# Gated linear recurrence and banded attention, then a product-key GELU expert layer

A Trainium2 kernel in raw Bass, and a series of changes to it. Each change is traced through the code, then its result is given.

The sync engine streams weight tiles into two slots, the scalar engine writes a rounded part and GpSimd or the vector engine the remainder, and the tensor engine forms each product with these weights from three matmuls over these parts. A projection stage feeds a recurrence over 16 chunks, with a running `state` in four slots, and a banded attention with sinks. Product keys then select the gates, which are built as one-hot products in the eight banks of `ps`, drained into `piece` and stored to `gates_dram`. The expert stage runs 32 groups of four tiles: `period` on the sync and scalar engines, `group` and `add_up` on the vector engine, `u_group` and `v_group` on the tensor engine. Buffers sit at fixed offsets and are reused by hand, and counting semaphores alone order the engines.

## The inputs

The reference program's inputs, by name, type and shape:

~~~text
x: float32 [1, 512, 1024]
meta_tokens: float32 [16, 1024]
mix_norm_g: float32 [1, 1024]
w_in: float32 [1, 1024, 4864]
b_gate: float32 [1, 2048]
hg_lb_logits: float32 [2, 512]
hg_norm_g: float32 [1, 512]
attn_sinks: float32 [1, 8]
w_branch_hg: float32 [1, 512, 1024]
w_branch_attn: float32 [1, 512, 1024]
w_out: float32 [1, 1024, 1024]
ffn_norm_g: float32 [1, 1024]
peer_w_q: float32 [1, 1024, 2048]
peer_subkeys: float32 [1, 8, 2, 128, 128]
peer_u: float32 [1, 16384, 1024]
peer_v: float32 [1, 16384, 1024]
final_norm_g: float32 [1024]
~~~

## The kernel

This version passes the check below. Parts that the changes do not touch are left out, as marked.

~~~python
from contextlib import ExitStack
import concourse.bass as bass
from concourse import mybir
F32 = mybir.dt.float32
F32R = mybir.dt.float32r
U32 = mybir.dt.uint32
ALU = mybir.AluOpType
ACT = mybir.ActivationFunctionType
AX_X = mybir.AxisListType.X
P = 128
D = 1024
DC = D // P
TOK = 512
TT = TOK // P
META = 16
LEN = META + TOK
EPS = 1e-6
HH = 4
CH = 32
HALF = CH // 2
NCH = TOK // CH
NBLK = LEN // HALF
TINY = 1e-37
AQ = 8
HD = 64
BAND = 2 * P
KEYS = BAND + META
HIDDEN = -1e30
RH = 8
RS = 2 * RH
NK = 128
TOP = 16
PAIRS = [TOP // (a + 1) for a in range(TOP)]
STARTS = [sum(PAIRS[:a]) for a in range(TOP)]
CAND = sum(PAIRS)
LOWEST = -3.0e38
Z_META = 10
Z_REST = 12
N_Z = Z_META + Z_REST
N_GATE = 16
T_GATE = N_Z
T_BRANCH = T_GATE + N_GATE
T_OUT = T_BRANCH + DC
T_KEYS = T_OUT + DC
T_WQ = T_KEYS + 2
N_TILES = T_WQ + RS
GRP = 4
NGRP = NK // GRP
GT = 64
NPIECE = TOK // GT
BATCH = 16
SPLIT = (("hi", "hi"), ("hi", "lo"), ("lo", "hi"))
def need(eng, semaphore, value):
    if not (isinstance(value, int) and value <= 0):
        eng.wait_ge(semaphore, value)
class Chain:
    def __init__(self, eng, sem):
        self.eng, self.sem, self.count = eng, sem, 0
    def done(self, ins):
        ins.then_inc(self.sem, 1)
        self.count += 1
        self.eng.wait_ge(self.sem, self.count)
def build(nc, xT, x, params, sinks, final_g, wstream, uT, v, gates_dram, out):
    ctx = ExitStack()
    with ctx:
        BASE = 16512
        def at(name, shape, dt, offset):
            return nc.alloc_sbuf_tensor_at(name, shape, dt, offset=BASE + offset)
        def sem(name):
            return ctx.enter_context(nc.semaphore(name))
# ... lines 71 to 94 left out
        q_z, og_z, aq_z = zr[:, 0:4], zr[:, 4:8], zr[:, 8:12]
        gates = at("gates", [P, N_GATE, TOK], F32, G0)
        raw = at("raw", [P, 2, D], F32, RING)
        w = {k: at("w" + k, [P, 2, D], F32R, RING + 8192 + i * 8192) for i, k in enumerate(("hi", "lo"))}
# ... lines 99 to 101 left out
        kk = at("kk", [P, HH, LEN], F32, E)
        qi = at("qi", [P, HH, TOK], F32, E + 8448)
        knat = at("knat", [P, TT, 512], F32, A)
        vnat = at("vnat", [P, TT, 512], F32, A + 8192)
        kmeta = at("kmeta", [META, 512], F32, A + 16384)
        vmeta = at("vmeta", [META, 512], F32, A + 18432)
        avnat = at("avnat", [P, TT, P], F32, A + 20480)
        avmeta = at("avmeta", [META, P], F32, A + 22528)
        atsc = at("atsc", [P, 2, KEYS + 8], F32, A + 23040)
        atp = at("atp", [P, 2, KEYS + 8], F32, A + 25280)
        atpT = at("atpT", [P, 2, BAND], F32, A + 27520)
        atpTm = at("atpTm", [META, 2, P], F32, A + 29568)
        state = at("state", [P, 4, 512], F32, X)
        within = at("within", [P, 2, HH, P], F32, X + 8192)
        osq = at("osq", [P, HH, TOK], F32, X + 12288)
        o_hg = at("o_hg", [P, HH, TOK], F32, B)
        orstd = at("orstd", [P, HH, TOK], F32, B + 8192)
        ohg = {k: at("ohg" + k, [P, HH, TOK], F32R, Z + i * 8192) for i, k in enumerate(("hi", "lo"))}
        oat = {k: at("oat" + k, [P, 4, TOK], F32R, E + i * 8192) for i, k in enumerate(("hi", "lo"))}
        m = {k: at("m" + k, [P, DC, TOK], F32R, A + i * 16384) for i, k in enumerate(("hi", "lo"))}
        mtmp = at("mtmp", [P, 2, 2, TOK], F32, B)
        acc = at("acc", [P, TT, D], F32, Z + Z_META * LEN * 4 + 8192)
        ynat = at("ynat", [P, TT, D], F32, E)
        ysq = at("ysq", [P, 2, D], F32, A)
        hT = {k: at("hT" + k, [P, DC, TOK], F32R, G0 + i * 16384) for i, k in enumerate(("hi", "lo"))}
        keys = {k: at("keys" + k, [P, RS, NK], F32R, E + 16384 + i * 8192) for i, k in enumerate(("hi", "lo"))}
        q2 = {k: at("q2" + k, [P, 2, TOK], F32R, A + i * 4096) for i, k in enumerate(("hi", "lo"))}
        score = at("score", [P, 2, TT, NK], F32, A + 8192)
        scut = at("scut", [P, 2, TT, NK], F32, A + 12288)
        top_v = at("top_v", [P, TT, RS, TOP], F32, A + 16384)
        top_i = at("top_i", [P, TT, RS, TOP], U32, A + 20480)
        top_f = at("top_f", [P, TT, RS, TOP], F32, A + 24576)
        step_f = at("step_f", [P, TT, RS, TOP], F32, A + 28672)
        cand = at("cand", [P, TT * RH, CAND], F32, A + 32768)
        ccut = at("ccut", [P, TT * RH, CAND], F32, A + 39168)
        best = at("best", [P, TT, RH, TOP], F32, E)
        pos_u = at("pos_u", [P, TT * RH, TOP], U32, E + 2048)
        pos = at("pos", [P, TT, RH, TOP], F32, E + 4096)
        gate = at("gate", [P, TT, RH, TOP], F32, E + 6144)
        tot = at("tot", [P, 2, TT * RH], F32, E + 8192)
        ei = at("ei", [P, TT, RH, TOP], F32, E + 8448)
        ej = at("ej", [P, TT, RH, TOP], F32, E + 10496)
        posb = at("posb", [P, TT, RH, TOP], F32, E + 12544)
        tmp_i = at("tmp_i", [P, TT, RH, TOP], F32, A + 47616)
        tmp_j = at("tmp_j", [P, TT, RH, TOP], F32, A + 45568)
        cols = at("cols", [P, 3, TOK], F32, E + 40960)
        hot_i = at("hot_i", [P, 2, BATCH, NK], F32, E + 0)
        hot_g = at("hot_g", [P, 2, BATCH, NK], F32, E + 16384)
        hot_j = at("hot_j", [P, BATCH, NK], F32, E + 32768)
        piece = at("piece", [P, 2, NK, GT], F32, A)
        vw = {k: at("vw" + k, [P, GRP, D], F32R, A + i * 16384) for i, k in enumerate(("hi", "lo"))}
        act_w = {k: at("aw" + k, [P, 2, GRP, TOK], F32R, A + 32768 + i * 16384) for i, k in enumerate(("hi", "lo"))}
        gelu = at("gelu", [P, 2, TOK], F32, A + 65536)
        prod = at("prod", [P, 2, TOK], F32, A + 69632)
        uraw = at("uraw", [P, 2, D], F32, RING)
        uw = {k: at("uw" + k, [P, 2, D], F32R, RING + 8192 + i * 8192) for i, k in enumerate(("hi", "lo"))}
        vraw = at("vraw", [P, GRP, D], F32, E)
        gmat = at("gmat", [P, 2, NPIECE, GRP, GT], F32, E + 16384)
        fin_g = at("fin_g", [P, D], F32, E)
        fin_o = at("fin_o", [P, TT, D], F32, A)
        ps = ctx.enter_context(nc.psum_tensor("ps", [P, 8, 512], F32))
# ... lines 163 to 169 left out
        S = {n: sem(n) for n in names.split()}
        w_in, g_store, u_in, gm_in = ([sem(f"{n}{k}") for k in range(2)] for n in ("w_in", "g_store", "u_in", "gm_in"))
        block = ctx.enter_context(nc.Block())
        def key_step(c, a):
            return step_f[:].rearrange("p t (h c) a -> p t h c a", c=2)[:, :, :, c, a:a + 1].to_broadcast([P, TT, RH, TOP])
        @block.sync
        def _(sp):
            sp.dma_start(xt[:], xT).then_inc(S["xt_in"], 16)
            sp.dma_start(par[:], params).then_inc(S["par_in"], 16)
            sp.dma_start(sink[:], sinks.to_broadcast([P, AQ])).then_inc(S["par_in"], 16)
            for k in range(2):
                sp.dma_start(raw[:, k, :], wstream[k]).then_inc(w_in[k], 16)
# ... lines 182 to 189 left out
            for c in range(NPIECE):
                sp.wait_ge(S["g_out"], (c + 1) * GT // 4)
                sp.dma_start(gates_dram[:, c].rearrange("g j r -> j g r"),
                             piece[:, c % 2].rearrange("p (g i) t -> p g (i t)", i=GRP)).then_inc(g_store[c % 2], 16)
            for k in range(2):
                sp.wait_ge(g_store[k], 16 * NPIECE // 2)
            sp.wait_ge(S["g_mm"], TOK // 4)
            sp.dma_start(gmat[:, 0], gates_dram[0].rearrange("c j r -> j c r")).then_inc(gm_in[0], 16)
            for n in (2, 3):
                sp.wait_ge(S["u_lo"], n - 1)
                sp.dma_start(uraw[:, n % 2, :], uT[n]).then_inc(u_in[n % 2], 16)
            def period(g, s, more=True):
                if more:
                    for b in range(GRP):
                        sp.wait_ge(S["u_lo"], g * GRP + (GRP + b - 1))
                        sp.dma_start(uraw[:, b % 2, :], uT[bass.ds(g * GRP + (GRP + b), 1)]
                                     .rearrange("o p d -> p (o d)")).then_inc(u_in[b % 2], 16)
                        if b == 1:
                            need(sp, S["prod_ok"], g * GRP)
                            sp.dma_start(gmat[:, 1 - s], gates_dram[bass.ds(g + 1, 1)]
                                         .rearrange("o c j r -> j (o c) r")).then_inc(gm_in[1 - s], 16)
                need(sp, S["v_lo"], g * GRP)
                sp.dma_start(vraw[:], v[bass.ds(g * GRP, GRP)].rearrange("i j d -> j i d")).then_inc(S["v_in"], 16)
            period(0, 0)
            with sp.Fori(0, NGRP // 2 - 1, 1) as it:
                period(it * 2 + 1, 1)
                period(it * 2 + 2, 0)
            period(NGRP - 1, 1, more=False)
            sp.wait_ge(S["v_lo"], NGRP * GRP)
            sp.dma_start(fin_g[:], final_g.to_broadcast([P, D])).then_inc(S["fin_in"], 16)
            for tt in range(TT):
                sp.wait_ge(S["fin_ok"], tt + 1)
                sp.dma_start(out[tt * P:(tt + 1) * P, :], fin_o[:, tt, :]).then_inc(S["stored"], 16)
            sp.wait_ge(S["stored"], 16 * TT)
        @block.gpsimd
        def _(pool):
            chain = Chain(pool, poo)
            pool.memset(ones[:], 1.0)
            pool.memset(eps[:], EPS)
            pool.iota(iota[:], [[1, P]], base=0, channel_multiplier=0, allow_small_or_imprecise_dtypes=True)
            pool.memset(ident[:], 0.0)
            pool.memset(bandmask[:], 0.0)
            pool.memset(within[:], 0.0)
            chain.done(pool.memset(chunkmask[:], 1.0))
            chain.done(pool.affine_select(out=ident[:], in_=ident[:], compare_op=ALU.not_equal, fill=1.0,
                                          base=0, pattern=[[-1, P]], channel_multiplier=1))
            chain.done(pool.affine_select(out=bandmask[:, 0:P], in_=bandmask[:, 0:P], compare_op=ALU.is_gt,
                                          fill=HIDDEN, base=0, pattern=[[1, P]], channel_multiplier=-1))
            chain.done(pool.affine_select(out=bandmask[:, P:BAND], in_=bandmask[:, P:BAND], compare_op=ALU.is_ge,
                                          fill=HIDDEN, base=0, pattern=[[-1, P]], channel_multiplier=1))
            for r in range(P // CH):
                band = chunkmask[r * CH:(r + 1) * CH, :]
                chain.done(pool.affine_select(out=band, in_=band, compare_op=ALU.is_ge, fill=0.0,
                                              base=0, pattern=[[1, CH]], channel_multiplier=-1))
            pool.sem_inc(S["consts"], 1)
            def split_lo(n, k, dst):
                pool.wait_ge(S["w_hi"], n + 1)
                pool.tensor_tensor(dst["lo"], raw[:, k, :], dst["hi"].bitcast(F32), ALU.subtract).then_inc(S["w_lo"], 1)
            def slot(k):
                return {part: w[part][:, k, :] for part in w}
            with pool.Fori(0, T_KEYS // 2, 1) as it:
                for k in range(2):
                    split_lo(it * 2 + k, k, slot(k))
            for k in range(2):
                split_lo(T_KEYS + k, k, {p: keys[p][:, k * RH:(k + 1) * RH, :].rearrange("p r n -> p (r n)") for p in keys})
            with pool.Fori(T_WQ // 2, N_TILES // 2, 1) as it:
                for k in range(2):
                    split_lo(it * 2 + k, k, slot(k))
            pool.wait_ge(S["pos_ok"], 1)
            chain.done(pool.tensor_copy(ei[:], key_step(0, 0)))
            for a in range(1, TOP):
# ... lines 261 to 266 left out
            def weigh(it):
                for s in range(2):
                    n = it * 2 + s
                    pool.wait_ge(S["hotj_ok"], n + 1)
                    need(pool, S["g_mm"], it * 8 + (4 * s - 4))
                    pool.tensor_tensor(hot_g[:, s], hot_j[:],
                                       cols[:, 2, bass.ds(n * BATCH, BATCH)].unsqueeze(2).to_broadcast([P, BATCH, NK]),
                                       ALU.mult).then_inc(S["hotg_ok"], 1)
            pool.wait_ge(S["col_ok"], 3)
            weigh(0)
            with pool.Fori(1, TOK // BATCH // 2, 1) as it:
                weigh(it)
        def transposed_dst(n):
            if n < 4:
                return knat[:, n, :]
            if n < 8:
                return vnat[:, n - 4, :]
            return {8: kmeta[:], 9: vmeta[:], 10: avnat[:].rearrange("p t c -> p (t c)"), 11: avmeta[:]}[n]
        def transposed_src(n):
            dst = transposed_dst(n)
            return ps[0:dst.shape[0], 2 + n % 2, 0:dst.shape[1]]
        @block.scalar
        def _(act):
            def split_hi(n, k, dst=None):
                act.wait_ge(w_in[k], (n - k) * 8 + 16)
                if not isinstance(n, int) or n < T_KEYS:
                    need(act, S["w_used"], n - 1)
                elif n >= T_WQ:
                    act.wait_ge(S["w_used"], n - 3)
                act.activation(w["hi"][:, k, :] if dst is None else dst, raw[:, k, :], ACT.Copy).then_inc(S["w_hi"], 1)
            act.wait_ge(S["lb_max"], 1)
            act.activation(lbw[:, 3:5], lbw[:, 1:3], ACT.Exp).then_inc(S["lb_exp"], 1)
# ... lines 299 to 324 left out
            for tt in range(TT):
                act.wait_ge(S["o_mm"], (tt + 1) * P // CH)
                act.activation(o_hg[:, :, tt * P:(tt + 1) * P], ps[:, tt % 2, :].rearrange("p (h t) -> p h t", h=HH),
                               ACT.Copy).then_inc(S["o_out"], 1)
            act.wait_ge(S["o_out"], TT)
            act.activation(osq[:], o_hg[:], ACT.Square).then_inc(S["osq_ok"], 1)
            act.wait_ge(S["og_used"], 1)
            for h in range(HH):
# ... lines 333 to 335 left out
            def exponentials(n):
                s, lo = n % 2, P if n < AQ else 0
                act.wait_ge(S["amax"], n + 1)
                need(act, S["atr_mm"], n - 1)
                act.activation(atp[:, s, lo:KEYS + 1], atsc[:, s, lo:KEYS + 1], ACT.Exp, bias=atstat[:, 0, s:s + 1],
                               accum_out=atstat[:, 1, s:s + 1]).then_inc(S["aexp"], 1)
            def turned(n):
                s, lo = n % 2, P if n < AQ else 0
                act.wait_ge(S["atr_mm"], n + 1)
                need(act, S["apv_mm"], n - 1)
                act.activation(atpT[:, s, lo:BAND], ps[:, 4 + s, lo:BAND], ACT.Copy).then_inc(S["atr_out"], 1)
                act.activation(atpTm[:, s, :], ps[0:META, 4 + s, BAND:BAND + P], ACT.Copy).then_inc(S["atr_out"], 1)
# ... lines 348 to 384 left out
                    act.wait_ge(S["w_used"], T_KEYS + n + 1)
                    need(act, S["s_mm"], n - 1)
                    act.activation(q2["hi"][:, n % 2, :], ps[:, n % 2, :], ACT.Copy).then_inc(S["q_hi"], 1)
                    if T_WQ + n + 2 < N_TILES:
                        split_hi(T_WQ + n + 2, n % 2)
                if n >= 1:
                    act.wait_ge(S["s_mm"], n)
                    need(act, S["s_used"], n - 2)
                    act.activation(score[:, (n - 1) % 2], ps[:, 2 + (n - 1) % 2, :].rearrange("p (t n) -> p t n", t=TT),
                                   ACT.Copy).then_inc(S["s_out"], 1)
            act.wait_ge(S["soft"], 1)
            act.activation(gate[:], best[:], ACT.Exp).then_inc(S["soft_exp"], 1)
            with act.Fori(0, NPIECE // 2, 1) as it:
                for c in range(2):
                    for q in range(GT // 4):
                        act.wait_ge(S["g_mm"], it * (2 * GT // 4) + (c * (GT // 4) + q + 1))
                        if q == 0:
                            act.wait_ge(g_store[c], it * 16)
                        act.activation(piece[:, c, :, q * 4:q * 4 + 4].rearrange("p i t -> p t i"),
                                       ps[:, q % 8, :].rearrange("p (t i) -> p t i", t=4), ACT.Copy).then_inc(S["g_out"], 1)
            def u_split(n, k):
                act.wait_ge(u_in[k], (n - k) * 8 + 16)
                need(act, S["u_mm"], n - 1)
                act.activation(uw["hi"][:, k, :], uraw[:, k, :], ACT.Copy).then_inc(S["u_hi"], 1)
            def v_split(g, b):
                if b == 0:
                    act.wait_ge(S["v_in"], g * 16 + 16)
                    need(act, S["o2_mm"], g * 8)
                act.activation(vw["hi"][:, b, :], vraw[:, b, :], ACT.Copy).then_inc(S["v_hi"], 1)
            def period(g, s, more_u=True, first=False):
                for b in range(GRP):
                    n = g * GRP + b
                    if more_u or b < 2:
                        u_split(n + 2, b % 2)
                    act.wait_ge(S["u_mm"], n + 1)
                    need(act, S["prod_ok"], n - 1)
                    act.activation(gelu[:, b % 2, :], ps[:, b % 2, :], ACT.Gelu).then_inc(S["gelu_ok"], 1)
                    if not first:
                        v_split(g - 1, b)
                    act.wait_ge(S["prod_ok"], n + 1)
                    if b == 0:
                        need(act, S["o2_mm"], g * 8 - 8)
                    act.activation(act_w["hi"][:, s, b, :], prod[:, b % 2, :], ACT.Copy).then_inc(S["aw_hi"], 1)
            u_split(0, 0)
            u_split(1, 1)
            for k in range(2):
                act.wait_ge(g_store[k], 16 * NPIECE // 2)
            period(0, 0, first=True)
            with act.Fori(0, NGRP // 2 - 1, 1) as it:
                period(it * 2 + 1, 1)
                period(it * 2 + 2, 0)
            period(NGRP - 1, 1, more_u=False)
            for b in range(GRP):
                v_split(NGRP - 1, b)
            for tt in range(TT):
                act.wait_ge(S["o2_out"], NGRP * 8 - 8 + 2 * tt + 2)
                need(act, S["fss_ok"], tt)
                act.activation(gelu[:].rearrange("p s t -> p (s t)"), acc[:, tt, :], ACT.Square,
                               accum_out=rowstat[:, 0, tt:tt + 1]).then_inc(S["fss_ok"], 1)
            act.wait_ge(S["fss_ok"], TT)
            act.activation(rowstat[:, 1, :], rowstat[:, 0, :], ACT.Sqrt, bias=eps[:], scale=1.0 / D).then_inc(S["fsd_ok"], 1)
        @block.vector
        def _(dve):
# ... lines 448 to 460 left out
            for c in range(DC):
                dve.scalar_tensor_tensor(out=xt[:, c, :], in0=xt[:, c, :], scalar=mix_g[:, c:c + 1], in1=rstd[:],
                                         op0=ALU.mult, op1=ALU.mult).then_inc(S["yf_ok"], 1)
            for c in range(DC):
                dve.wait_ge(S["yhi_ok"], c + 1)
# ... lines 466 to 502 left out
            for h in range(HH):
                ends = decay[:, h, :].rearrange("p (b i) -> p b i", i=HALF)[:, :, HALF - 1]
                ins = dve.tensor_tensor(ecol[:, h, :], ends[:, 0:NBLK - 1:2], ends[:, 1:NBLK:2], ALU.mult)
            chain.done(ins)
            for h in range(HH):
                ins = dve.tensor_tensor(chunks(qi[:, h, :]), chunks(q_z[:, h, :]),
                                        ecol[:, h, :].unsqueeze(2).to_broadcast([P, NCH, CH]), ALU.mult)
            ins.then_inc(S["hg_ok"], 1)
            for n in range(0, 12, 2):
                dve.wait_ge(S["tr_mm"], n + 1)
                dve.tensor_copy(transposed_dst(n), transposed_src(n)).then_inc(S["tr_out_v"], 1)
            dve.wait_ge(S["upd_mm"], 1)
            dve.tensor_copy(state[:, 0, :], ps[:, 4, :]).then_inc(S["state_ok"], 1)
            for c in range(NCH):
                if c * CH % P == 0:
                    tt = c * CH // P
                    dve.wait_ge(S["wsc_mm"], tt + 1)
                    need(dve, S["o_mm"], (tt - 1) * P // CH)
                    for r in range(P // CH):
                        own = slice(r * CH, (r + 1) * CH)
                        ins = dve.tensor_tensor(within[own, tt % 2, :, own],
                                                ps[own, 6 + tt % 2, 0:HH * CH].rearrange("p (h t) -> p h t", h=HH),
                                                chunkmask[own].unsqueeze(1).to_broadcast([CH, HH, CH]), ALU.mult)
                    ins.then_inc(S["within_ok"], 1)
                if c < NCH - 1:
                    dve.wait_ge(S["upd_mm"], c + 2)
                    dve.wait_ge(S["state_ok"], c + 1)
                    need(dve, S["o_mm"], c - 2)
                    for h in range(HH):
                        head = slice(h * P, (h + 1) * P)
                        ins = dve.scalar_tensor_tensor(out=state[:, (c + 1) % 4, head], in0=state[:, c % 4, head],
                                                       scalar=ecol[:, h, c:c + 1], in1=ps[:, 4 + (c + 1) % 2, head],
                                                       op0=ALU.mult, op1=ALU.add)
                    ins.then_inc(S["state_ok"], 1)
            dve.wait_ge(S["og_sig"], 1)
            for h in range(HH):
                ins = dve.scalar_tensor_tensor(out=og_z[:, h, :], in0=og_z[:, h, :], scalar=hg_g[:, h:h + 1],
                                               in1=orstd[:, h, :], op0=ALU.mult, op1=ALU.mult)
            ins.then_inc(S["og_used"], 1)
            dve.wait_ge(S["og_used"], 1)
            dve.wait_ge(S["o_out"], TT)
            chain.done(dve.tensor_tensor(og_z, og_z, o_hg[:], ALU.mult))
            def logits(n):
                s, lo = n % 2, P if n < AQ else 0
                dve.wait_ge(S["asc_mm"], n + 1)
                need(dve, S["aexp"], n - 1)
                head = n % 2 * 4 + n % AQ // 2
                dve.tensor_copy(atsc[:, s, KEYS:KEYS + 1], sink[:, head:head + 1])
                chain.done(dve.scalar_tensor_tensor(out=atsc[:, s, lo:KEYS], in0=ps[:, 6 + s, lo:KEYS],
                                                    scalar=HD ** -0.5, in1=bandmask[:, lo:KEYS],
                                                    op0=ALU.mult, op1=ALU.add))
                dve.tensor_reduce(atstat[:, 0, s:s + 1], atsc[:, s, lo:KEYS + 1], AX_X, ALU.max,
                                  negate=True).then_inc(S["amax"], 1)
            def normalise(n):
                s, lo = n % 2, P if n < AQ else 0
                dve.wait_ge(S["aexp"], n + 1)
                chain.done(dve.reciprocal(atstat[:, 2, s:s + 1], atstat[:, 1, s:s + 1]))
                dve.tensor_scalar(atp[:, s, lo:KEYS], atp[:, s, lo:KEYS], atstat[:, 2, s:s + 1], None,
                                  ALU.mult).then_inc(S["anorm"], 1)
            def attention_lo(tt):
                own = slice(tt * P, (tt + 1) * P)
                dve.wait_ge(S["oat_hi"], tt + 1)
                dve.tensor_tensor(oat["lo"][:, :, own], ps[:, tt % 2, :].rearrange("p (c t) -> p c t", c=4),
                                  oat["hi"][:, :, own].bitcast(F32), ALU.subtract).then_inc(S["oat_ok"], 1)
            dve.wait_ge(S["consts"], 1)
            for n in range(TT * AQ + 1):
# ... lines 569 to 572 left out
                if n in (4, 8, 12, 16):
                    h = n // 4 - 1
                    dve.wait_ge(S["osd_ok"], h + 1)
                    chain.done(dve.reciprocal(orstd[:, h, :], orstd[:, h, :]))
                    dve.tensor_tensor(o_hg[:, h, :], og_z[:, h, :], orstd[:, h, :], ALU.mult).then_inc(S["ohg_f"], 1)
                if n > AQ and n % AQ == 2:
                    attention_lo(n // AQ - 1)
# ... lines 580 to 598 left out
            for n in range(2 * TT):
                own = acc[:, n // 2, n % 2 * 512:(n % 2 + 1) * 512]
                dve.tensor_tensor(own, own, ps[:, n, :], ALU.add).then_inc(S["acc_ok"], 1)
            dve.wait_ge(S["ysd_ok"], 1)
            chain.done(dve.reciprocal(rowstat[:, 2, :], rowstat[:, 1, :]))
            for tt in range(TT):
                dve.tensor_scalar(ynat[:, tt, :], acc[:, tt, :], rowstat[:, 2, tt:tt + 1], None,
                                  ALU.mult).then_inc(S["ynat_ok"], 1)
            for c in range(DC):
                dve.wait_ge(S["ht_hi"], c + 1)
# ... lines 609 to 683 left out
            dve.tensor_tensor(gs, gs, tot[:, 1, :].unsqueeze(2).to_broadcast([P, TT * RH, TOP]),
                              ALU.mult).then_inc(S["gate_ok"], 1)
            for q in range(3):
                dve.wait_ge(S["col_mm"], q + 1)
                dve.tensor_copy(cols[:, q, :], ps[:, 4 + q, :]).then_inc(S["col_ok"], 1)
            def one_hot(it):
                for s in range(2):
                    n = it * 2 + s
                    own = bass.ds(n * BATCH, BATCH)
                    spread = lambda q: cols[:, q, own].unsqueeze(2).to_broadcast([P, BATCH, NK])
                    every = iota[:].unsqueeze(1).to_broadcast([P, BATCH, NK])
                    need(dve, S["hotg_ok"], n)
                    dve.tensor_tensor(hot_j[:], every, spread(1), ALU.is_equal).then_inc(S["hotj_ok"], 1)
                    need(dve, S["g_mm"], it * 8 + (4 * s - 4))
                    dve.tensor_tensor(hot_i[:, s], every, spread(0), ALU.is_equal).then_inc(S["hoti_ok"], 1)
            dve.wait_ge(S["col_ok"], 3)
            one_hot(0)
            with dve.Fori(1, TOK // BATCH // 2, 1) as it:
                one_hot(it)
            def u_split(n, k):
                dve.wait_ge(S["u_hi"], n + 1)
                dve.tensor_tensor(uw["lo"][:, k, :], uraw[:, k, :], uw["hi"][:, k, :].bitcast(F32),
                                  ALU.subtract).then_inc(S["u_lo"], 1)
            def v_split(g, b):
                dve.wait_ge(S["v_hi"], g * GRP + (b + 1))
                dve.tensor_tensor(vw["lo"][:, b, :], vraw[:, b, :], vw["hi"][:, b, :].bitcast(F32),
                                  ALU.subtract).then_inc(S["v_lo"], 1)
            def group(g, s, more_u=True, first=False):
                for b in range(GRP):
                    n = g * GRP + b
                    if more_u or b < 2:
                        u_split(n + 2, b % 2)
                    if b == 0:
                        dve.wait_ge(gm_in[s], g * 8 + (16 - 8 * s))
                    dve.wait_ge(S["gelu_ok"], n + 1)
                    need(dve, S["aw_ok"], n - 1)
                    dve.tensor_tensor(prod[:, b % 2, :].rearrange("p (c t) -> p c t", c=NPIECE),
                                      gelu[:, b % 2, :].rearrange("p (c t) -> p c t", c=NPIECE),
                                      gmat[:, s, :, b, :], ALU.mult).then_inc(S["prod_ok"], 1)
                    if not first:
                        v_split(g - 1, b)
                    dve.wait_ge(S["aw_hi"], n + 1)
                    dve.tensor_tensor(act_w["lo"][:, s, b, :], prod[:, b % 2, :], act_w["hi"][:, s, b, :].bitcast(F32),
                                      ALU.subtract).then_inc(S["aw_ok"], 1)
            def add_up(g):
                for j in range(8):
                    own = acc[:, j // 2, j % 2 * 512:(j % 2 + 1) * 512]
                    dve.wait_ge(S["o2_mm"], g * 8 + (j + 1))
                    dve.tensor_tensor(own, own, ps[:, 2 + j % 4, :], ALU.add).then_inc(S["o2_out"], 1)
            u_split(0, 0)
            u_split(1, 1)
            group(0, 0, first=True)
            with dve.Fori(0, NGRP // 2 - 1, 1) as it:
                group(it * 2 + 1, 1)
                add_up(it * 2)
                group(it * 2 + 2, 0)
                add_up(it * 2 + 1)
            group(NGRP - 1, 1, more_u=False)
            for b in range(GRP):
                if b == 0:
# ... lines 744 to 749 left out
            for tt in range(TT):
                dve.scalar_tensor_tensor(out=fin_o[:, tt, :], in0=acc[:, tt, :], scalar=rowstat[:, 2, tt:tt + 1],
                                         in1=fin_g[:], op0=ALU.mult, op1=ALU.mult).then_inc(S["fin_ok"], 1)
        @block.tensor
        def _(pe):
            def three(dst, lhs, rhs, first, last):
                for i, (a, b) in enumerate(SPLIT):
                    ins = pe.matmul(dst, lhs[a], rhs[b], start=first and i == 0, stop=last and i == 2)
                return ins
            def parts(t, *index):
                return {k: t[k].__getitem__((slice(None),) + index) for k in t}
            def project(k, rhs, dst, meta=None):
                for c in range(DC):
                    lhs = parts(w, k, slice(c * P, (c + 1) * P))
                    for i, (a, b) in enumerate(SPLIT):
                        ends = dict(start=c == 0 and i == 0, stop=c == DC - 1 and i == 2)
                        if meta is not None:
                            pe.matmul(meta, lhs[a], rhs[b][:, c, 0:META], **ends)
                        own = rhs[b][:, c, META:LEN] if rhs is y else rhs[b][:, c, :]
                        ins = pe.matmul(dst, lhs[a], own, **ends)
                return ins
# ... lines 771 to 778 left out
            def z_tiles(n, k, meta):
                pe.wait_ge(S["w_lo"], n + 1)
                need(pe, S["z_out"], n - 1)
                project(k, y, ps[:, k, :], ps[:, 2 + k, 0:META] if meta else None).then_inc(S["w_used"], 1)
            for k in range(2):
                z_tiles(k, k, True)
# ... lines 785 to 811 left out
            for k in ("tr_out_v", "tr_out_s"):
                pe.wait_ge(S[k], 6)
            def chunk(c):
                return slice(c * CH, (c + 1) * CH)
            def rows(c):
                return slice(c * CH % P, c * CH % P + CH)
            def update(j):
                need(pe, S["state_ok"], j - 1)
                for h in range(HH):
                    head = slice(h * P, (h + 1) * P)
                    if j == 0:
                        k_, v_ = kmeta[:, head], vmeta[:, head]
                    else:
                        k_, v_ = (t[rows(j - 1), (j - 1) * CH // P, head] for t in (knat, vnat))
                    ins = pe.matmul(ps[:, 4 + j % 2, head], k_, v_, start=True, stop=True)
                ins.then_inc(S["upd_mm"], 1)
            update(0)
            for c in range(NCH):
                tt = c * CH // P
                if c * CH % P == 0:
                    need(pe, S["within_ok"], tt - 1)
                    for cc in range(c, c + P // CH):
                        for h in range(HH):
                            ins = pe.matmul(ps[rows(cc), 6 + tt % 2, h * CH:(h + 1) * CH],
                                            kk[:, h, META + cc * CH:META + (cc + 1) * CH], q_z[:, h, chunk(cc)],
                                            start=True, stop=True)
                    ins.then_inc(S["wsc_mm"], 1)
                if c < NCH - 1:
                    update(c + 1)
                if c * CH % P == 0:
                    pe.wait_ge(S["within_ok"], tt + 1)
                    need(pe, S["o_out"], tt - 1)
                    for h in range(HH):
                        pe.matmul(ps[:, tt % 2, h * P:(h + 1) * P], vnat[:, tt, h * P:(h + 1) * P],
                                  within[:, tt % 2, h, :], start=h == 0, stop=False)
                pe.wait_ge(S["state_ok"], c + 1)
                for h in range(HH):
                    head = slice(h * P, (h + 1) * P)
                    dst = ps[:, tt % 2, h * P + c * CH % P:h * P + c * CH % P + CH]
                    ins = pe.matmul(dst, state[:, c % 4, head], qi[:, h, chunk(c)], start=False,
                                    stop=h == HH - 1 and (c + 1) * CH % P == 0)
                ins.then_inc(S["o_mm"], 1)
            pe.wait_ge(S["osq_ok"], 1)
            for h in range(HH):
                need(pe, S["osd_ok"], h - 1)
                pe.matmul(ps[:, 2 + h % 2, :], ones[:], osq[:, h, :], start=True, stop=True).then_inc(S["osum_mm"], 1)
            pe.wait_ge(S["state_ok"], NCH)
            pe.wait_ge(S["o_out"], TT)
            def scores(n):
                tt, c, kv, s = n // AQ, n % AQ // 2, slice(n % 2 * HD, (n % 2 + 1) * HD), n % 2
                need(pe, S["amax"], n - 1)
                lo = P if tt == 0 else 0
                q_ = aq_z[kv, c, tt * P:(tt + 1) * P]
                pe.matmul(ps[:, 6 + s, lo:BAND], q_, ak_z[kv, META + (tt - 1) * P + lo:META + (tt + 1) * P],
                          start=True, stop=True)
                pe.matmul(ps[:, 6 + s, BAND:KEYS], q_, ak_z[kv, 0:META], start=True, stop=True).then_inc(S["asc_mm"], 1)
            def turn(n):
                tt, s = n // AQ, n % 2
                pe.wait_ge(S["anorm"], n + 1)
                need(pe, S["atr_out"], 2 * (n - 1))
                for q in range(0 if tt else 1, 2):
                    pe.transpose(ps[:, 4 + s, q * P:(q + 1) * P], atp[:, s, q * P:(q + 1) * P], ident[:])
                pe.transpose(ps[0:META, 4 + s, BAND:BAND + P], atp[:, s, BAND:KEYS], ident[:]).then_inc(S["atr_mm"], 1)
            def values(n):
                tt, c, kv, s = n // AQ, n % AQ // 2, slice(n % 2 * HD, (n % 2 + 1) * HD), n % 2
                pe.wait_ge(S["atr_out"], 2 * (n + 1))
                if n % AQ == 0:
                    need(pe, S["oat_ok"], tt - 1)
                dst = ps[kv, tt % 2, c * P:(c + 1) * P]
                if tt:
                    pe.matmul(dst, avnat[:, tt - 1, kv], atpT[:, s, 0:P], start=True, stop=False)
                pe.matmul(dst, avnat[:, tt, kv], atpT[:, s, P:BAND], start=tt == 0, stop=False)
                pe.matmul(dst, avmeta[:, kv], atpTm[:, s, :], start=False, stop=True).then_inc(S["apv_mm"], 1)
            for n in range(TT * AQ + 2):
                if n < TT * AQ:
# ... lines 887 to 940 left out
            def gate_matrices(it):
                for s in range(2):
                    n = it * 2 + s
                    pe.wait_ge(S["hotg_ok"], n + 1)
                    pe.wait_ge(S["hoti_ok"], n + 1)
                    for q in range(BATCH // 4):
                        bank = s * 4 + q
                        need(pe, S["g_out"], it * 8 + (bank - 7))
                        for t in range(4):
                            ins = pe.matmul(ps[:, bank, t * P:(t + 1) * P], hot_g[:, s, q * 4 + t, :],
                                            hot_i[:, s, q * 4 + t, :], start=True, stop=True)
                        ins.then_inc(S["g_mm"], 1)
# ... lines 953 to 956 left out
            def u_group(g):
                for b in range(GRP):
                    n = g * GRP + b
                    pe.wait_ge(S["u_lo"], n + 1)
                    need(pe, S["gelu_ok"], n - 1)
                    for c in range(DC):
                        ins = three(ps[:, b % 2, :], parts(uw, b % 2, slice(c * P, (c + 1) * P)), parts(hT, c),
                                    c == 0, c == DC - 1)
                    ins.then_inc(S["u_mm"], 1)
            def v_group(g, s):
                pe.wait_ge(S["aw_ok"], g * GRP + GRP)
                pe.wait_ge(S["v_lo"], g * GRP + GRP)
                for j in range(2 * TT):
                    need(pe, S["o2_out"], g * 8 + (j - 3))
                    for b in range(GRP):
                        ins = three(ps[:, 2 + j % 4, :], parts(act_w, s, b, slice(j // 2 * P, (j // 2 + 1) * P)),
                                    parts(vw, b, slice(j % 2 * 512, (j % 2 + 1) * 512)), b == 0, b == GRP - 1)
                    ins.then_inc(S["o2_mm"], 1)
            pe.wait_ge(S["g_out"], TOK // 4)
            u_group(0)
            u_group(1)
# ... lines 978 to 984 left out
def kernel(x, meta_tokens, mix_norm_g, w_in, b_gate, hg_lb_logits, hg_norm_g, attn_sinks, w_branch_hg,
# ... lines 986 to 990 left out
    def columns(t):
        return a(t).reshape(-1, P).T
    def blocks(t):
        t = a(t)
        return t.reshape(DC, P, t.shape[1] // P, P).transpose(2, 1, 0, 3).reshape(-1, P, D)
# ... lines 996 to 1025 left out
    ins = [nc.dram_tensor(k, t.shape, F32, kind="ExternalInput").ap() for k, t in arrays.items()]
    gates_dram = nc.dram_tensor("gates_dram", [NGRP, NPIECE, P, GRP * GT], F32, kind="Internal").ap()
    out = nc.dram_tensor("out", (TOK, D), F32, kind="ExternalOutput").ap()
# ... lines 1029 to 1032 left out
~~~

## The check

Each version is built for the chip and then run in the instruction-level simulator with its race detector on. The run must end, and the outputs must be finite and agree with the reference within bounds. A version can fail by a data race (a PSUM bank conflict among them), a semaphore race, a deadlock, NaN or inf, wrong values, a read of memory that it has not written, or a refusal by the build. The simulator fills memory that was never written with NaN and refuses most reads of bytes that still belong to an earlier tile.

## Change 1, to the kernel above

~~~diff
--- before.py
+++ after.py
@@ -394,14 +394,17 @@
                                    ACT.Copy).then_inc(S["s_out"], 1)
             act.wait_ge(S["soft"], 1)
             act.activation(gate[:], best[:], ACT.Exp).then_inc(S["soft_exp"], 1)
-            with act.Fori(0, NPIECE // 2, 1) as it:
+            def pieces(it):
                 for c in range(2):
                     for q in range(GT // 4):
                         act.wait_ge(S["g_mm"], it * (2 * GT // 4) + (c * (GT // 4) + q + 1))
                         if q == 0:
-                            act.wait_ge(g_store[c], it * 16)
+                            need(act, g_store[c], it * 16)
                         act.activation(piece[:, c, :, q * 4:q * 4 + 4].rearrange("p i t -> p t i"),
                                        ps[:, q % 8, :].rearrange("p (t i) -> p t i", t=4), ACT.Copy).then_inc(S["g_out"], 1)
+            pieces(0)
+            with act.Fori(1, NPIECE // 2, 1) as it:
+                pieces(it)
             def u_split(n, k):
                 act.wait_ge(u_in[k], (n - k) * 8 + 16)
                 need(act, S["u_mm"], n - 1)
~~~

The change moves the scalar engine's draining of gate matrices into a function `pieces`, calls it once with 0 ahead of a loop that now starts at 1, and replaces the direct wait on `g_store[c]` with `need`. Two things are to be checked: whether each rewrite of `piece[:, c]` follows the store that last read it, and whether the `g_mm` thresholds still match each bank of `ps` in order.

`NPIECE` is 8, so `pieces(0)` and trips 1 to 3 of `act.Fori(1, NPIECE // 2, 1)` make four passes over both halves of `piece`. The sync engine adds 16 to `g_store[c % 2]` for each stored piece. When pass `it` rewrites half `c`, exactly `it` stores have read that half, and `need(act, g_store[c], it * 16)` waits for all of them. In `pieces(0)` the value is the integer 0 and `need` emits nothing; a wait for 0 holds nothing back, and no store has read the half yet. Each rewrite therefore follows its last reader.

Drain `q` of half `c` is number 32 * it + 16 * c + q, and its `g_mm` threshold is that number plus one. `gate_matrices` raises `g_mm` once per bank, with `bank = s * 4 + q`, so fill k lies in bank k modulo 8. Since 32 and 16 are multiples of 8, `ps[:, q % 8, :]` is that same bank. The four passes raise `g_out` 128 times, which is the `TOK // 4` that the tensor engine awaits.

Verdict: it passes the check.

Result: the version passed the check.

## Change 2, on top of change 1

~~~diff
--- before.py
+++ after.py
@@ -49,6 +49,7 @@
 GT = 64
 NPIECE = TOK // GT
 BATCH = 16
+V_SPLITS = ((0, 1), (2,), (3,), ())
 SPLIT = (("hi", "hi"), ("hi", "lo"), ("lo", "hi"))
 def need(eng, semaphore, value):
     if not (isinstance(value, int) and value <= 0):
@@ -417,13 +418,13 @@
             def period(g, s, more_u=True, first=False):
                 for b in range(GRP):
                     n = g * GRP + b
+                    for vb in V_SPLITS[b] if not first else ():
+                        v_split(g - 1, vb)
                     if more_u or b < 2:
                         u_split(n + 2, b % 2)
                     act.wait_ge(S["u_mm"], n + 1)
                     need(act, S["prod_ok"], n - 1)
                     act.activation(gelu[:, b % 2, :], ps[:, b % 2, :], ACT.Gelu).then_inc(S["gelu_ok"], 1)
-                    if not first:
-                        v_split(g - 1, b)
                     act.wait_ge(S["prod_ok"], n + 1)
                     if b == 0:
                         need(act, S["o2_mm"], g * 8 - 8)
@@ -714,6 +715,8 @@
             def group(g, s, more_u=True, first=False):
                 for b in range(GRP):
                     n = g * GRP + b
+                    for vb in V_SPLITS[b] if not first else ():
+                        v_split(g - 1, vb)
                     if more_u or b < 2:
                         u_split(n + 2, b % 2)
                     if b == 0:
@@ -723,8 +726,6 @@
                     dve.tensor_tensor(prod[:, b % 2, :].rearrange("p (c t) -> p c t", c=NPIECE),
                                       gelu[:, b % 2, :].rearrange("p (c t) -> p c t", c=NPIECE),
                                       gmat[:, s, :, b, :], ALU.mult).then_inc(S["prod_ok"], 1)
-                    if not first:
-                        v_split(g - 1, b)
                     dve.wait_ge(S["aw_hi"], n + 1)
                     dve.tensor_tensor(act_w["lo"][:, s, b, :], prod[:, b % 2, :], act_w["hi"][:, s, b, :].bitcast(F32),
                                       ALU.subtract).then_inc(S["aw_ok"], 1)
~~~

The change moves the `v_split` calls ahead of `u_split` in `period` and `group`, distributing them over the steps by a new table `V_SPLITS`. Two things are to be checked: whether the load counted by `v_in` can be issued without any `u_lo` increment that now comes after `v_split`, and whether the `o2_mm` count awaited before `vw` is rewritten can be reached from work already issued.

Ahead of loading group g - 1 of `v`, the sync engine waits for `u_lo` 4g + 2, `prod_ok` 4g - 4 and `v_lo` 4g - 4. On the vector engine, group g - 1 reaches `u_lo` 4g + 2 with the `u_split` of step 3, and `v_lo` 4g - 4 with block 3 at step 2; `prod_ok` 4g - 4 ends with group g - 2. All of these stand ahead of `v_split(g - 1, 0)`. The `u_split` now behind it gives only increment 4g + 3, so the load needs nothing later.

`v_split(g - 1, 0)` awaits `o2_mm` 8(g - 1), the end of `v_group(g - 2)`. That call needs `aw_ok` 4(g - 1) from group g - 2, `v_lo` 4(g - 1) from group g - 1 and `o2_out` 8(g - 2) + 4 from `add_up(g - 2)`, which the vector engine runs before group g. In the kernel, `u_group(g)` needs `u_lo` 4g + 3, which stands behind `add_up(g - 2)` and its wait for the same `o2_mm`; so `v_group(g - 2)` precedes `u_group(g)`. Both engines follow one `V_SPLITS`, so `v_hi` is raised in the order it is awaited.

Verdict: it passes the check.

Result: the version passed the check.

## Change 3, to the kernel above

~~~diff
--- before.py
+++ after.py
@@ -112,8 +112,8 @@
         atpT = at("atpT", [P, 2, BAND], F32, A + 27520)
         atpTm = at("atpTm", [META, 2, P], F32, A + 29568)
         state = at("state", [P, 4, 512], F32, X)
-        within = at("within", [P, 2, HH, P], F32, X + 8192)
-        osq = at("osq", [P, HH, TOK], F32, X + 12288)
+        within = at("within", [P, TT, HH, CH], F32, X + 8192)
+        osq = at("osq", [P, HH, TOK], F32, X + 10240)
         o_hg = at("o_hg", [P, HH, TOK], F32, B)
         orstd = at("orstd", [P, HH, TOK], F32, B + 8192)
         ohg = {k: at("ohg" + k, [P, HH, TOK], F32R, Z + i * 8192) for i, k in enumerate(("hi", "lo"))}
@@ -142,7 +142,7 @@
         ei = at("ei", [P, TT, RH, TOP], F32, E + 8448)
         ej = at("ej", [P, TT, RH, TOP], F32, E + 10496)
         posb = at("posb", [P, TT, RH, TOP], F32, E + 12544)
-        tmp_i = at("tmp_i", [P, TT, RH, TOP], F32, A + 47616)
+        tmp_i = at("tmp_i", [P, TT, RH, TOP], F32, E + 14592 - 256)
         tmp_j = at("tmp_j", [P, TT, RH, TOP], F32, A + 45568)
         cols = at("cols", [P, 3, TOK], F32, E + 40960)
         hot_i = at("hot_i", [P, 2, BATCH, NK], F32, E + 0)
@@ -229,7 +229,6 @@
             pool.iota(iota[:], [[1, P]], base=0, channel_multiplier=0, allow_small_or_imprecise_dtypes=True)
             pool.memset(ident[:], 0.0)
             pool.memset(bandmask[:], 0.0)
-            pool.memset(within[:], 0.0)
             chain.done(pool.memset(chunkmask[:], 1.0))
             chain.done(pool.affine_select(out=ident[:], in_=ident[:], compare_op=ALU.not_equal, fill=1.0,
                                           base=0, pattern=[[-1, P]], channel_multiplier=1))
@@ -517,13 +516,9 @@
                 if c * CH % P == 0:
                     tt = c * CH // P
                     dve.wait_ge(S["wsc_mm"], tt + 1)
-                    need(dve, S["o_mm"], (tt - 1) * P // CH)
-                    for r in range(P // CH):
-                        own = slice(r * CH, (r + 1) * CH)
-                        ins = dve.tensor_tensor(within[own, tt % 2, :, own],
-                                                ps[own, 6 + tt % 2, 0:HH * CH].rearrange("p (h t) -> p h t", h=HH),
-                                                chunkmask[own].unsqueeze(1).to_broadcast([CH, HH, CH]), ALU.mult)
-                    ins.then_inc(S["within_ok"], 1)
+                    dve.tensor_tensor(within[:, tt], ps[:, 6 + tt % 2, 0:HH * CH].rearrange("p (h t) -> p h t", h=HH),
+                                      chunkmask[:].unsqueeze(1).to_broadcast([P, HH, CH]), ALU.mult
+                                      ).then_inc(S["within_ok"], 1)
                 if c < NCH - 1:
                     dve.wait_ge(S["upd_mm"], c + 2)
                     dve.wait_ge(S["state_ok"], c + 1)
@@ -841,15 +836,12 @@
                 if c * CH % P == 0:
                     pe.wait_ge(S["within_ok"], tt + 1)
                     need(pe, S["o_out"], tt - 1)
-                    for h in range(HH):
-                        pe.matmul(ps[:, tt % 2, h * P:(h + 1) * P], vnat[:, tt, h * P:(h + 1) * P],
-                                  within[:, tt % 2, h, :], start=h == 0, stop=False)
                 pe.wait_ge(S["state_ok"], c + 1)
                 for h in range(HH):
                     head = slice(h * P, (h + 1) * P)
                     dst = ps[:, tt % 2, h * P + c * CH % P:h * P + c * CH % P + CH]
-                    ins = pe.matmul(dst, state[:, c % 4, head], qi[:, h, chunk(c)], start=False,
-                                    stop=h == HH - 1 and (c + 1) * CH % P == 0)
+                    pe.matmul(dst, state[:, c % 4, head], qi[:, h, chunk(c)], start=True, stop=False)
+                    ins = pe.matmul(dst, vnat[rows(c), tt, head], within[rows(c), tt, h, :], start=False, stop=True)
                 ins.then_inc(S["o_mm"], 1)
             pe.wait_ge(S["osq_ok"], 1)
             for h in range(HH):
~~~

The change stores `within` as compact per-chunk blocks, multiplies each block beside its chunk's state product, and moves `osq` and `tmp_i`. Two things are to be checked: whether each `start=True` matmul into `ps[:, tt % 2]` leaves the sums of other heads and chunks intact, and whether `tmp_i` at its new offset shares no bytes with a buffer live at the same time.

Each state product overwrites 32 columns with `start=True`, and the `vnat` product adds to them directly behind it. The Trainium skill's page on PSUM states that a first matmul clears the bank's written bits and not its data, so finished columns keep their sums. But `vnat[rows(c), tt, head]` spans partitions 0 to 31 for chunk 0 and 32 to 63 for chunk 1. These are different row tiles, both writing all 128 partitions of bank 0, and that page leaves their ordering to software.

Chunk 1 waits for `state_ok` 2. The vector engine raises it after `upd_mm` 2, which `update(1)` gave before chunk 0's products; its `o_mm` wait has value -2 and is skipped. No wait ahead of chunk 1's products covers `o_mm` 1, so the last `vnat` product of chunk 0 and the first of chunk 1 are unordered.

`tmp_i` holds 2048 bytes from `E + 14336`, while `posb` ends at `E + 14592`: 256 bytes are shared. Their uses are not printed, and the chunk loop collides without them.

Verdict: it fails with a data race.

Result: the version failed with a data race.

~~~text
PsumBankConflict: PSUM bank conflict (core 0): PE WRITE(ps) and the earlier PE WRITE(ps) both use PSUM bank 0, partitions 0-31, and nothing orders them: the earlier instruction is PE instruction #1245 and engine PE is only synchronized with PE instructions through #1237. PSUM collision: two Tensor Engine matmuls from different row tiles (stationary operands at SBUF partitions 0 and 32, tiling mode 32x128) write the same PSUM bank quadrant (partitions 0-127 and 0-127) without ordering. The PE array runs different row tiles of one tiling mode concurrently; on trn2 this is NRT error 1004 (PSUM_COLLISION) at 4 or more fp32 columns per matmul and silently wrong sums at 1-2 columns. Order the two with a semaphore wait, or put them on different banks. (neuron-cc's scheduler fences such pairs, in a pass concourse does not run; Tile serializes the accesses to each PSUM bank.)
[cut]
~~~

## Change 4, to the kernel above

~~~diff
--- before.py
+++ after.py
@@ -430,9 +430,11 @@
             for k in range(2):
                 act.wait_ge(g_store[k], 16 * NPIECE // 2)
             period(0, 0, first=True)
-            with act.Fori(0, NGRP // 2 - 1, 1) as it:
+            period(1, 1)
+            with act.Fori(1, NGRP // 2 - 1, 1) as it:
+                period(it * 2, 0)
                 period(it * 2 + 1, 1)
-                period(it * 2 + 2, 0)
+            period(NGRP - 2, 0)
             period(NGRP - 1, 1, more_u=False)
             for b in range(GRP):
                 v_split(NGRP - 1, b)
~~~

The change regroups the scalar engine's calls of `period`, placing groups 1 and `NGRP - 2` outside the loop and pairing an even group with the following odd one inside it. Two things are to be checked: whether every group from 0 to `NGRP - 1` runs once, in order, with its own slot `s`, and whether the waits on `v_in` and `o2_mm` in `v_split` keep their values for each group.

`NGRP` is 32. The scalar engine now runs `period(0, 0, first=True)` and `period(1, 1)`, then 14 trips with `it` from 1 to 14, which give groups 2 and 3 up to 28 and 29. `period(NGRP - 2, 0)` is group 30 and `period(NGRP - 1, 1, more_u=False)` is group 31. Every even group carries slot 0 and every odd group slot 1. Group 30 keeps `more_u` true and splits tiles 122 to 125; group 31 splits 126 and 127. Each group therefore runs once, in order, with its own slot.

At block 0, `v_split(g - 1, b)` awaits `v_in` g * 16 and `o2_mm` (g - 1) * 8. The trip variable enters these only through the group number, so groups 2 to 29 keep their values. Group 30 awaits 480 and 232, which are 30 loads and 29 finished matmul groups. In `period(1, 1)` the second value is the integer 0, and `need` drops a wait that would pass at once; no `v_group` has yet read `vw`. The thresholds are unchanged.

Verdict: it passes the check.

Result: the version passed the check.

## Change 5, on top of change 1

~~~diff
--- before.py
+++ after.py
@@ -433,9 +433,11 @@
             for k in range(2):
                 act.wait_ge(g_store[k], 16 * NPIECE // 2)
             period(0, 0, first=True)
-            with act.Fori(0, NGRP // 2 - 1, 1) as it:
+            period(1, 1)
+            with act.Fori(1, NGRP // 2 - 1, 1) as it:
+                period(it * 2, 0)
                 period(it * 2 + 1, 1)
-                period(it * 2 + 2, 0)
+            period(NGRP - 2, 0)
             period(NGRP - 1, 1, more_u=False)
             for b in range(GRP):
                 v_split(NGRP - 1, b)
~~~

The change takes `period(1, 1)` and `period(NGRP - 2, 0)` out of the scalar engine's loop, which now runs an even group and then an odd one per iteration. Two things are to be checked: whether the `u_in` and `u_mm` thresholds in `u_split` equal the former ones for every group, and whether the sequence of groups and slots `s` still agrees with `group` on the vector engine.

`period` calls `u_split(n + 2, b % 2)` with `n = g * GRP + b`, so both thresholds come from the tile number. Tile t in slot k awaits `u_in[k]` (t - k) * 8 + 16, which is 16 for every load of that slot up to t. It also awaits `u_mm` t - 1, which covers tile t - 2, the last reader of that slot of `uw`. Group 1 starts at tile 6 with 64 and 5, group 2 at tile 10 with 96 and 9, group 30 at tile 122 with 992 and 121. In the version it starts from, `it * 2 + 1` and `it * 2 + 2` give the same group numbers, hence the same values.

The vector engine runs `group(0, 0, first=True)`, 15 trips covering groups 1 to 30, then group 31. The scalar engine runs groups 0 and 1, 14 trips covering 2 to 29, then 30 and 31. Both take slot 0 for even and 1 for odd groups. `gelu_ok`, `prod_ok` and `aw_hi` count tiles, never trips, so the different loop bounds leave every handshake paired.

Verdict: it passes the check.

Result: the version passed the check.
